# A change to a kernel

A Trainium2 kernel in raw Bass. Each change is traced through the code before it is run; then its result is given, and at the end why.

## The inputs

From the reference program:

~~~python
D_MODEL = 1024
BATCH = 1
SEQ = 512
DEPTH = 4
N_MIXERS = 3
N_FOX_LAYERS = (DEPTH + 2) // 3
N_GLA_LAYERS = (DEPTH + 1) // 3
N_GDN_LAYERS = DEPTH // 3
RMS_EPS = 1e-6
FOX_HEADS = 8
FOX_HEAD_DIM = D_MODEL // FOX_HEADS
FOX_WIDTH = FOX_HEADS * FOX_HEAD_DIM
FOX_BLOCK = 128
FOX_FGATE_BIAS = 3.0
FOX_IN_DIM = 4 * FOX_WIDTH + FOX_HEADS
GLA_HEADS = 4
GLA_KEY_DIM = D_MODEL // 2 // GLA_HEADS
GLA_VAL_DIM = D_MODEL // GLA_HEADS
GLA_WIDTH = GLA_HEADS * GLA_VAL_DIM
GLA_RANK = 16
GLA_TAU = 16.0
GLA_CHUNK = 64
GLA_IN_DIM = 2 * GLA_HEADS * GLA_KEY_DIM + 2 * GLA_WIDTH + GLA_RANK
GDN_QK_HEADS = 4
GDN_V_HEADS = 8
GDN_HEAD_DIM = D_MODEL // GDN_V_HEADS
GDN_WIDTH = GDN_V_HEADS * GDN_HEAD_DIM
GDN_CONV = 4
GDN_CHUNK = 64
GDN_CONV_DIM = 2 * GDN_QK_HEADS * GDN_HEAD_DIM + GDN_WIDTH
GDN_IN_DIM = GDN_CONV_DIM + GDN_WIDTH + 2 * GDN_V_HEADS
DEPTH_2 = 2
CHUNK = 64
Q_BLOCK = 128
N_MIXERS_2 = 2
ATTN_HEADS = 8
ATTN_HEAD_DIM = 64
ROPE_DIM = ATTN_HEAD_DIM // 4
def setup_inputs(seed=0):
    out = dict(first_inputs(seed))
    for name, value in second_inputs(seed + 1).items():
        if name != "x":
            out[name + "_2"] = value
    return out
def setup_inputs(seed=0):
    import zlib
    import numpy as np
    out = dict(_drawn_inputs(seed))
    spreads = {}
    factors = {'fox_q_gain': 8.0,
     'fox_k_gain': 8.0,
     'gla_o_gain': 3.705,
     'gdn_o_gain': 5.068,
     'attn_lambda_q1_2': 171.264,
     'attn_lambda_q2_2': 8.0,
     'attn_lambda_k2_2': 8.0,
     'attn_subln_g_2': 126.862,
     'attn_lambda_k1_2': 8.0}
    for name, (base, spread) in spreads.items():
        noise = np.random.default_rng([zlib.crc32(name.encode()), seed]).standard_normal(out[name].shape)
        drawn = base * np.exp(spread * noise) if base else spread * noise
        out[name] = jnp.asarray(drawn.astype(out[name].dtype))
    for name, factor in factors.items():
        out[name] = (out[name] * factor).astype(out[name].dtype)
    return out
~~~

## The kernel

This version passes the check below. Parts that the changes do not touch are left out, as marked.

~~~python
from contextlib import ExitStack
import concourse.bass as bass
import numpy as np
from concourse import mybir
F32 = mybir.dt.float32
F32R = mybir.dt.float32r
BF16 = mybir.dt.bfloat16
ALU = mybir.AluOpType
ACT = mybir.ActivationFunctionType
AX = mybir.AxisListType.X
P = 128
SEQ = 512
D = 1024
TT = SEQ // P
# ... lines 15 to 22 left out
GDN_QK = 4
GDN_V = 8
ATTN_HEADS = 8
CHUNK = 64
RMS_EPS = 1e-6
LN_EPS = 1e-5
ALPHA = 4 ** 0.25
NEG = -1e30
LAM_INIT = 0.8 - 0.6
# ... lines 32 to 44 stand in the diff
def head_piece(n):
    if n < 24:
        return 3 + n // 8, n // 2 % 4, n % 2
    return None
# ... lines 49 to 52 left out
SCORE_BANKS = ((0, 1), (2, 3), (4, 7))
OUT_BATCHES = (slice(24), slice(24, 28), slice(28, 32))
OTHER = (slice(CHUNK, P), slice(CHUNK))
# ... lines 56 to 68 left out
        for tt in range(TT):
# ... lines 70 to 75 left out
def lane(tt, g):
    return 2 * (tt % 2) + g
def rotary_tables():
# ... lines 79 to 81 left out
    table = np.zeros((2, P, SEQ), np.float32)
    table[0] = 1.0
    for c in range(0, P, P // 2):
        for m, sign in enumerate((-1.0, 1.0)):
            table[0, c + half * m:c + half * m + half] = np.cos(angle)
            table[1, c + half * m:c + half * m + half] = sign * np.sin(angle)
    return table
def block_masks():
    row, col = np.arange(P)[:, None], np.arange(P)[None, :]
# ... lines 91 to 97 stand in the diff
    at = dict(pair=0, full=0, filled=0, act=0, dve=0, gated=0, small=0, loads=0, rms=0, roots=0,
              squares=0, norms=0, added=0, ln=0, mixer={})
    def stage(kind, pairs=0, panels=0, full=0, filled=0, act=0, dve=0, gated=0,
              small=0, loads=0, rms=0, roots=0, squares=0, norms=0, added=0, ln=0, **more):
# ... lines 102 to 105 left out
        before = stages[-1] if stages else None
# ... lines 107 to 112 left out
        earlier = [s["norm"] for s in stages if "norm" in s]
# ... lines 114 to 136 left out
    def project(weights, layer, col, panels, rows, by, to, gated=0, sides=()):
# ... lines 138 to 180 left out
def six_mixer_stack(nc, t, out):
# ... lines 182 to 184 left out
    with ctx:
# ... lines 186 to 195 left out
        buf_a = sb("A", 96, [P, 8, SEQ])
# ... lines 197 to 257 left out
        wq = [sb(f"w_and_queries_{m}", (112, 80)[m], [P, GDN_V, 4, CHUNK]) for m in range(2)]
        k_dec = [heads(f"keys_decayed_{m}", (124, 92)[m]) for m in range(2)]
        qk_dec = [narrow(f"scores_decayed_{m}", 120 + 2 * m) for m in range(2)]
        solve_tiles = [[(heads if n == "solve_3" else narrow)(f"{n}_{parity}", at + offset) for n, offset in (
            ("cross_blocks", 0), ("inverse_transposed", 2), ("solve_1", 4), ("solve_2", 6), ("solve_3", 8), ("solve_4", 12))]
            for parity, at in enumerate((160, 64))]
        delta_state = heads("delta_state", 184)
        v_new = heads("values_new", 188)
# ... lines 266 to 272 stand in the diff
        out_norms = sb("gdn_out_norms", 198.75, [P, 4, 32])
        out_squares = sb("gdn_out_squares", 199.25, [P, P])
        selector = sb("row_selector", 192, [P, 16, P])
# ... lines 276 to 294 left out
        bank = [ctx.enter_context(nc.psum_tensor(f"bank{n}", [P, SEQ], F32)) for n in range(8)]
        def sem(name):
            return ctx.enter_context(nc.semaphore(name))
# ... lines 298 to 314 left out
        dve_step = sem("dve_own_step")
# ... lines 316 to 344 left out
        gdn = {n: sem("gdn_" + n) for n in (
            "silu", "rows", "turned", "logits", "logs", "g", "sums", "columns", "exps", "factors", "spread", "qk_ready", "keys_full",
            "keys_rows", "z_taken", "values_full", "values_rows", "selector", "out_squares", "out_means", "out_roots", "out_normed", "out_turned")}
        solve = {n: [sem(f"gdn_{n}_{q}") for q in range(4)] for n in (
# ... lines 349 to 352 left out
        def four_own(q):
            return bank[q][:, 0:4 * CHUNK].rearrange("p (a n) -> p a n", n=CHUNK)
        recur = {n: [sem(f"gdn_{n}_{g}") for g in range(2)] for n in (
            "ws", "v_new", "update", "state", "out_full", "out_free")}
        def solved(eng, g, tt, n, also=("act", "dve")):
            for name, steps in (("act", ACT_STEPS), ("dve", DVE_STEPS)):
                if n in steps and name in also:
                    eng.wait_ge(solve[name][lane(tt, g)], len(steps) * (tt // 2) + steps.index(n) + 1)
# ... lines 361 to 411 left out
        block = ctx.enter_context(nc.Block())
        @block.sync
        def _(sp):
            for tt in range(TT):
                sp.dma_start(x[:, tt], t["x"][0, tt * P:tt * P + P]).then_inc(x_loaded[tt], 16)
            def load_slot(pair, odd, parts):
                if not (isinstance(pair, int) and pair == 0):
                    sp.wait_ge(w_split, 8 * pair - 4 + 4 * odd)
                for dst, src in parts:
                    sp.dma_start(raw[:, odd][dst], src).then_inc(w_loaded[odd], 16)
            for st in stages:
# ... lines 423 to 457 left out
                if st["kind"] == "ffn_up":
                    half = COLS // 2
                    ws = [t[n][st["layer"]].rearrange("(kt p) n -> p kt n", p=P) for n in ("ffn_w_gate_2", "ffn_w_up_2")]
# ... lines 461 to 522 left out
        def _(pe):
# ... lines 524 to 563 left out
            def panel(pair, four, hi, lo, rows, wait_set, begin=dict, between=None, after_ln=False, turned=0):
                halves = 2 if between else 1
# ... lines 566 to 733 left out
            for st in stages:
# ... lines 735 to 742 left out
                if kind == "join":
# ... lines 744 to 835 left out
                    by_pair = st["norm"] in ("ln1", "ln2") and not st["last"]
# ... lines 837 to 1019 left out
                if kind == "gla":
# ... lines 1021 to 1046 left out
                    for tt in range(TT):
# ... lines 1048 to 1058 left out
                        for half in range(2):
# ... lines 1060 to 1063 left out
                            for h in range(GLA_HEADS if c else 0):
                                for m in range(2):
                                    at = (h % 2) * 256 + m * P + CHUNK * half
                                    ins = pe.matmul(bank[4 + h // 2][:, at:at + CHUNK],
# ... lines 1068 to 1070 left out
                                                    skip_group_check=True)
# ... lines 1072 to 1093 left out
                if kind == "gdn":
# ... lines 1095 to 1134 left out
                    def build(tt, g):
# ... lines 1136 to 1141 left out
                        ins.then_inc(solve["full"][lane(tt, g)], 1)
                    def products(tt, g):
                        pe.wait_ge(solve["decays"][lane(tt, g)], 3 * (tt // 2) + 2)
                        for m in range(2):
                            for i in range(2):
                                for c in range(2):
                                    at = slice(tt * P + CHUNK * c, tt * P + CHUNK * c + CHUNK)
                                    right = buf_a[:, (0 if m else GDN_QK) + 2 * g + i, at]
                                    ins = pe.matmul(bank[lane(tt, g)][halves[c], (2 * m + i) * CHUNK:(2 * m + i + 1) * CHUNK],
                                                    buf_a[:, GDN_QK + 2 * g + i, at], right, start=True, stop=True)
                        ins.then_inc(solve["full"][lane(tt, g)], 1)
                    def step(tt, g, n, left, right, flip=False):
                        if n > 1:
# ... lines 1155 to 1165 stand in the diff
                        for crossed in range(2):
                            if crossed:
                                crossings[0] += 1
                                ins.then_inc(first_quadrants, 1)
                                pe.wait_ge(first_quadrants, crossings[0])
                            for i in range(4):
                                for c, rows in enumerate(halves):
                                    d = halves[1 - c if crossed else c]
                                    at = i * P + CHUNK * c
                                    ins = pe.matmul(bank[lane(tt, g)][d, at:at + CHUNK], keys[rows, 4 * g + i, d],
                                                    solved_by[rows, 4 * g + i], start=True, stop=True)
                        ins.then_inc(solve["full"][lane(tt, g)], 1)
                    def solve_step(tt, g, n):
                        cross, inverse, x1, x2, x3, x4 = own_chunk(tt % 2)
# ... lines 1180 to 1182 left out
                        if n == 1:
                            pe.wait_ge(solve["prepared"][lane(tt, g)], 5 * (tt // 2) + 3)
# ... lines 1185 to 1216 left out
                        if n == 13:
                            step(tt, g, n, inverse, None, True)
                        if n == 14:
                            after(12)
                            step(tt, g, n, x3, x2)
                        if n == 15:
                            after(13, 14)
                            step(tt, g, n, x4, x2)
                        if n == 16:
# ... lines 1226 to 1233 stand in the diff
                        if c == 0:
                            pe.wait_ge(gdn["selector"], 1)
# ... lines 1236 to 1247 stand in the diff
                        pe.wait_ge(recur["v_new"][g], c + 1)
                        if c < 2 * TT - 1:
                            for i in range(4):
                                ins = pe.matmul(bank[6 + g][:, i * P:i * P + P], k_dec[tt % 2][rows, 4 * g + i],
                                                v_new[rows, 4 * g + i], start=True, stop=True)
                            ins.then_inc(recur["update"][g], 1)
                        for i in range(4):
                            ins = pe.matmul(bank[4 + g][OTHER[c % 2], i * P:i * P + P],
                                            qk_dec[tt % 2][rows, 4 * g + i, 0:CHUNK], v_new[rows, 4 * g + i], start=False,
                                            stop=i == 3, skip_group_check=True)
                        ins.then_inc(recur["out_full"][g], 1)
                    parts = list(GATE_PARTS)
                    for tt, g, turn in staggered():
                        if (tt, turn) == (1, 0):
                            pe.wait_ge(gdn["z_taken"], KT)
                        if turn == 0:
                            build(tt, g)
                        if turn == 1:
# ... lines 1266 to 1271 stand in the diff
                        for c, odd, k in parts[:PARTS_A_TIME]:
                            if odd == k == 0:
                                pe.wait_ge(gdn["z_taken"], c - 1)
                            piece(st["pair"] + c // 4, c % 4, odd, bank[2 + c % 2], False, k)
# ... lines 1276 to 1278 left out
        @block.scalar
        def _(act):
            steps = [0]
            def link(ins):
                steps[0] += 1
                ins.then_inc(act_step, 1)
                act.wait_ge(act_step, steps[0])
# ... lines 1286 to 1294 left out
            def load_vectors(st):
                if st["gated"]:
                    act.wait_ge(gated_low, st["gated"])
                for dst, src in prep_loads(st):
                    with nc.allow_non_contiguous_dma(reason="a few kilobytes of small vectors"):
                        act.dma_start(dst, src).then_inc(mixer_loaded, 16)
            def weights_high(pair, odd):
# ... lines 1302 to 1305 left out
                act.activation(w_hi[:, odd], raw[:, odd], ACT.Copy).then_inc(w_high, 1)
            def high(st, h):
# ... lines 1308 to 1311 left out
                act.activation(g_hi[:, h], gated_tile(st, h)[:], ACT.Copy).then_inc(gated_high, 1)
# ... lines 1313 to 1315 left out
            def inverse_root(st, norm, n_rows):
# ... lines 1317 to 1319 left out
                act.activation(y, y, ACT.Exp, scale=-0.5).then_inc(root_out, 1)
            def square_tiles(st, tiles, base=0, norm=0):
                squares = scratch(st, norm)["squares"]
                for k, src in enumerate(tiles):
# ... lines 1324 to 1328 left out
                    act.activation(o, src, ACT.Square).then_inc(squares_done, 1)
# ... lines 1330 to 1336 left out
            def side(st, name):
                for h in (int(name[-1]), int(name[-1]) + 1) if name.startswith("gla gates") else ():
                    act.wait_ge(gla["abs"], h + 1)
                    link(act.activation(gate_abs[:, h % 2], gate_abs[:, h % 2], ACT.Exp, scale=-1.0))
                    act.activation(gate_abs[:, h % 2], gate_abs[:, h % 2], ACT.Ln, bias=1.0).then_inc(gla["log"], 1)
                    act.wait_ge(gla["sums"], h + 1)
                    act.activation(decayed[:, h], gate_log[:, h % 2], ACT.Exp, scale=1 / 16.0)\
                        .then_inc(gla["decays"], 1)
                    act.activation(grown[:, h], gate_log[:, h % 2], ACT.Exp, scale=-1 / 16.0)\
# ... lines 1346 to 1353 stand in the diff
                    act.wait_ge(gdn["columns"], 1)
                    act.activation(small[:, 4], small[:, 2], ACT.Exp).then_inc(gdn["exps"], 1)
                    act.activation(small[:, 3], small[:, 3], ACT.Exp).then_inc(gdn["exps"], 1)
# ... lines 1357 to 1359 left out
            for st in stages:
                kind, nth = st["kind"], st["nth"]
                if kind in ("fill", "join"):
# ... lines 1363 to 1402 left out
                    def standardise(tt):
                        act.wait_ge(row_factors, st["ln"] + tt + 1)
                        act.activation(x[:, tt], x[:, tt], ACT.Identity, bias=soft[:, 8 + tt:9 + tt],
                                       scale=stat[:, 8 + tt:9 + tt]).then_inc(rows_ready, 1)
                    def scale_and_high(p, g):
# ... lines 1408 to 1414 left out
                        for k in range(4):
                            kt = 4 * g + k
                            ins = act.activation(work[:, kt], bank[4 * p + kt // 2][:, (kt % 2) * 2 * P:(kt % 2 + 1) * 2 * P],
                                                 ACT.Identity, bias=norm_cols[:, 1, kt:kt + 1],
                                                 scale=norm_cols[:, 0, kt:kt + 1])
# ... lines 1420 to 1485 left out
                if kind == "ffn_up":
                    def up(j, four, first=False):
# ... lines 1488 to 1493 left out
                        for m in range(2):
# ... lines 1495 to 1497 left out
                            act.activation(o, hidden[:, m], ACT.Copy).then_inc(h_high, 1)
# ... lines 1499 to 1502 left out
                if kind == "fox":
# ... lines 1504 to 1516 left out
                    def exponentials(n):
# ... lines 1518 to 1522 left out
                        act.activation(fox_probs[:, n % 2, 0:keys], bank[2 + n % 3][:, 0:keys], ACT.Exp,
                                       bias=soft[:, n % 4:n % 4 + 1], accum_out=soft[:, 4 + n % 4:5 + n % 4])\
# ... lines 1525 to 1586 left out
                if kind == "attn":
                    act.wait_ge(diff["lam_in"], 1)
                    act.activation(lam_work[:, 0:2], lam_work[:, 0:2], ACT.Exp).then_inc(diff["lam_out"], 1)
# ... lines 1590 to 1593 left out
                    def take_head(p, pos):
# ... lines 1595 to 1598 left out
                        src = bank[pos] if p == 2 else bank[(4, 7)[pos % 2]]
                        act.activation(rotary_in[:], src[:], ACT.Copy).then_inc(diff["copied"], 1)
                    def pair_exponentials(n):
                        i = n % TT
                        keys = (i + 1) * P
                        for c in range(2):
# ... lines 1605 to 1608 left out
                            src = bank[SCORE_BANKS[score_slot(n)][c]]
                            act.activation(pair_probs[:, n % 2, c, 0:keys], src[:, 0:keys], ACT.Exp,
                                           bias=soft[:, k:k + 1], accum_out=soft[:, 6 + k:7 + k])\
# ... lines 1612 to 1619 left out
                    def take_out(h):
                        act.wait_ge(diff["weighed"], TT * h + TT)
                        act.activation(buf_d[:, h], bank[5][:], ACT.Copy).then_inc(diff["out_taken"], 1)
# ... lines 1623 to 1666 left out
                if kind == "gla":
# ... lines 1668 to 1672 left out
                    for tt in range(TT):
# ... lines 1674 to 1676 left out
                        act.activation(k_rows[:, tt], bank[4 + tt % 2][:], ACT.Copy).then_inc(gla["keys_rows"], 1)
# ... lines 1678 to 1704 left out
                if kind == "gdn":
# ... lines 1706 to 1719 left out
                    for tt in range(TT):
                        act.wait_ge(gdn["keys_full"], tt + 1)
                        act.activation(key_rows[:, tt], bank[6 + tt % 2][:], ACT.Copy).then_inc(gdn["keys_rows"], 1)
                    def decays(tt, g):
                        s, four, u = solve["decays"][lane(tt, g)], slice(4 * g, 4 * g + 4), tt // 2
                        cross, inverse, x1, x2, _, x4 = own_chunk(tt % 2)
                        x3 = solve_tiles[tt % 2][4]
                        act.wait_ge(solve["prepared"][lane(tt, g)], 5 * u + 1)
                        act.activation(x2[:, four], x2[:, four], ACT.Exp, scale=-1.0).then_inc(s, 1)
                        act.activation(x3[:, four], bank[lane(tt, g)][:].rearrange("p (a n) -> p a n", n=P), ACT.Exp)\
                            .then_inc(s, 1)
                        act.wait_ge(solve["prepared"][lane(tt, g)], 5 * u + 2)
                        o = qk_dec[tt % 2][:, four, 0:CHUNK]
                        act.activation(o, o, ACT.Exp).then_inc(s, 1)
                    def take_step(tt, g, n):
                        four = slice(4 * g, 4 * g + 4)
                        act.wait_ge(solve["full"][lane(tt, g)], n_full * (tt // 2) + 2 + n)
                        if n == 2:
                            act.wait_ge(solve["prepared"][lane(tt, g)], 5 * (tt // 2) + 4)
                        cross, inverse, x1, x2, x3, x4 = own_chunk(tt % 2)
                        dst = {1: x2, 2: x3, 3: x4, 5: x1, 6: x2, 8: x3, 10: x4, 11: x1, 12: x3, 13: x4, 15: x1}
                        if n == 16:
                            act.activation(wq[tt % 2][:, four, 0::3],
                                           bank[lane(tt, g)][:].rearrange("p (a c n) -> p a c n", c=2, n=CHUNK), ACT.Copy)\
                                .then_inc(solve["act"][lane(tt, g)], 1)
# ... lines 1745 to 1750 stand in the diff
                        act.activation(u_rows[rows, tt, 4 * g:4 * g + 4],
                                       bank[4 + g][OTHER[c % 2]].rearrange("p (a n) -> p a n", n=P), ACT.Copy)\
                            .then_inc(recur["out_free"][g], 1)
                    def square_out(tt, g, i):
                        act.wait_ge(recur["out_free"][g], 2 * tt + 2)
# ... lines 1756 to 1758 left out
                        act.activation(out_squares[:], u_rows[:, tt, 4 * g + i], ACT.Square, accum_out=out_norms[:, 0, n:n + 1])\
                            .then_inc(gdn["out_squares"], 1)
                    def out_root(k):
                        u, y = [out_norms[:, m, OUT_BATCHES[k]] for m in (0, 1)]
                        act.wait_ge(gdn["out_means"], k + 1)
                        link(act.activation(y, u, ACT.Ln))
                        act.activation(y, y, ACT.Exp, scale=-0.5).then_inc(gdn["out_roots"], 1)
                    finished = [c for c, odd, k in GATE_PARTS for _ in range(odd == 1 and k == HALF - 1)]
                    at_entry = [-(-GATE_PARTS.index((c, 1, HALF - 1)) // PARTS_A_TIME) for c in finished]
                    for entry, (tt, g, turn) in enumerate(staggered()):
                        if turn == 0:
# ... lines 1770 to 1775 stand in the diff
                            square_out(tt, g, SQUARE_TURNS.index(turn))
                        if entry in at_entry:
                            c = finished[at_entry.index(entry)]
                            wait_bank(act, st, c // 4, c % 4)
                            act.activation(buf_d[:, c], bank[2 + c % 2][:], ACT.Copy).then_inc(gdn["z_taken"], 1)
                        if (tt, g, turn) == (TT - 1, 1, BUILD_TURNS):
# ... lines 1782 to 1796 left out
        def _(dve):
            steps = [0]
            def link(ins):
                steps[0] += 1
                ins.then_inc(dve_step, 1)
                dve.wait_ge(dve_step, steps[0])
            def low(st, h):
                dve.wait_ge(gated_high, st["gated"] + h + 1)
                dve.tensor_tensor(g_lo[:, h], gated_tile(st, h)[:], g_hi[:, h].bitcast(F32), ALU.subtract).then_inc(gated_low, 1)
# ... lines 1806 to 1814 left out
            def norm_rows(st, src, n_rows, count, eps, norm=0, base=0, n_squares=16):
                dve.wait_ge(squares_used, st["squares"] + base + n_squares)
                u, y, t = [scratch(st, norm)[n][0:n_rows] for n in ("mean_squares", "reciprocals", "newton")]
                dve.tensor_scalar(u, src[0:n_rows], 1.0 / count, eps, ALU.mult, ALU.add).then_inc(root_in, 1)
# ... lines 1819 to 1829 left out
            def prep(st):
                dve.wait_ge(mixer_loaded, 16 * st["loads"])
                n = {"fox": FOX_HEADS, "gla": GLA_RANK, "gdn": 2 * GDN_V}.get(st["layer_kind"])
                if n:
                    link(dve.memset(s_pair[:].bitcast(F32), 0.0))
                    link(dve.tensor_copy(s_pair[:, :, 0:n], s_raw[:, :, 0:n]))
                    dve.tensor_tensor(s_pair[:, :, 32:32 + n], s_raw[:, :, 0:n], s_pair[:, :, 0:n].bitcast(F32),
                                      ALU.subtract).then_inc(small_split, 1)
# ... lines 1838 to 1852 left out
            def side(st, name, four):
                last = bank[4 * four + 3]
                if name.endswith("logits"):
                    n = {"gla": GLA_RANK, "gdn": 2 * GDN_V}[name.split()[0]]
                    dve.wait_ge(small_full, st["small"])
# ... lines 1858 to 1866 left out
                for h in (int(name[-1]), int(name[-1]) + 1) if name.startswith("gla gates") else ():
                    x_, a_ = gate_log[:, h % 2], gate_abs[:, h % 2]
                    dve.wait_ge(gla["gates"], h + 1)
                    if h >= 2:
                        dve.wait_ge(gla["decays"], 2 * h - 2)
# ... lines 1872 to 1876 left out
                    link(dve.tensor_tensor(a_, x_, a_, ALU.subtract))
                    dve.tensor_tensor_scan(x_, resets[:], a_, 0.0, ALU.mult, ALU.add).then_inc(gla["sums"], 1)
                if name == "gdn turned":
                    a, b = [last[:, 0:64].rearrange("p (t m n) -> p m t n", t=TT, m=2)[:, m] for m in range(2)]
# ... lines 1881 to 1893 stand in the diff
                    link(dve.tensor_copy(small[:, 2], columns[:, 0:32]))
                    link(dve.tensor_copy(cum_rows[0:GDN_V], last[0:GDN_V]))
# ... lines 1896 to 1902 stand in the diff
                kind, nth = st["kind"], st["nth"]
                if kind in ("fill", "join"):
                    norm, nth_fill = st["norm"], st["filled"] // 8
# ... lines 1906 to 1945 left out
                    def transposed_low(tt):
                        if st["last"]:
                            return
                        for n in (2 * tt, 2 * tt + 1):
# ... lines 1950 to 1952 left out
                            dve.tensor_tensor(xt_lo[at], bank[n][:].rearrange("p (k n) -> p k n", k=4),
                                              xt_hi[at].bitcast(F32), ALU.subtract).then_inc(dve_freed, 1)
# ... lines 1955 to 2041 left out
                if kind == "project":
# ... lines 2043 to 2047 left out
                    for j in range(st["panels"]):
                        if j < len(st.get("sides", ())) and st["sides"][j]:
                            side(st, st["sides"][j], j % 2)
                        for b in range(4 if st.get("by", "dve") == "dve" else 0):
                            wait_bank(dve, st, j, b)
                            src = bank[4 * (j % 2) + b]
                            n = 4 * j + b
                            if to in ("A", "B", "C"):
                                dst = {"A": buf_a, "B": buf_b, "C": buf_c}[to]
                                o = c_rows[:, b, COLS * j:COLS * j + COLS] if st["rows"] else dst[:, n]
                                dve.tensor_copy(o, src[:]).then_inc(dve_freed, 1)
# ... lines 2059 to 2069 left out
                            if to == "gated conv":
# ... lines 2071 to 2073 left out
                                dve.tensor_tensor(buf_a[:, n], buf_a[:, n], src[:], ALU.mult).then_inc(dve_freed, 1)
                                dve.wait_ge(dve_freed, st["dve"] + n + 1)
                                taps(buf_b[:, n], buf_a[:, n], [cols[:, 8 * k + n:8 * k + n + 1] for k in range(3)])
                            if to == "gate G":
# ... lines 2078 to 2080 left out
                                dve.tensor_tensor(gated_conv[:], buf_b[:, n], src[:], ALU.mult).then_inc(dve_freed, 1)
# ... lines 2082 to 2206 left out
                if kind == "attn":
# ... lines 2208 to 2212 left out
                    def pair_max(n):
                        for c in range(2):
# ... lines 2215 to 2220 left out
                            src = bank[SCORE_BANKS[score_slot(n)][c]]
# ... lines 2222 to 2232 left out
                    def rotate(p, pos):
                        c, h = 4 * (p - 2) + pos, 2 * (p - 2) + pos // 2
                        dst, scale = (buf_b[:, h], 1.0) if pos % 2 else (buf_a[:, h], 64 ** -.5)
# ... lines 2236 to 2281 left out
                    for h in range(ATTN_HEADS):
# ... lines 2283 to 2290 left out
                        dve.scalar_tensor_tensor(g_lo[:, h], bank[ROW_BANKS[h % len(ROW_BANKS)]][:], cols[:, 1:2], g_hi[:, h].bitcast(F32),
                                                 ALU.mult, ALU.subtract).then_inc(gated_low, 1)
                if kind == "gla":
                    dve.wait_ge(w_used[1], st["pair"])
                    for h in range(GLA_HEADS):
                        dve.wait_ge(gla["decays"], 2 * h + 2)
# ... lines 2297 to 2309 left out
                    for c in range(7):
# ... lines 2311 to 2315 left out
                        for g in range(2):
                            dve.wait_ge(gla["update"], 2 * c + g + 1)
                            for h in (2 * g, 2 * g + 1):
                                o = slice(h * 256, h * 256 + 256)
                                src = bank[6 + g][:, (h % 2) * 256:(h % 2) * 256 + 256]
# ... lines 2321 to 2345 left out
                if kind == "gdn":
                    def wide(ap, n=P):
                        return ap.unsqueeze(2).to_broadcast([P, ap.shape[1], n])
                    def four_of(b):
                        return bank[b][:].rearrange("p (a n) -> p a n", n=P)
# ... lines 2351 to 2365 left out
                    dve.tensor_copy(small[:, 7], small[:, 4]).then_inc(gdn["factors"], 1)
                    dve.wait_ge(gdn["values_rows"], 2 * TT)
                    def paired(ap):
                        return ap.unsqueeze(2).to_broadcast([P, 2, 2, ap.shape[2]])
                    def by_pair(ap):
                        return ap.rearrange("p (a b) n -> p a b n", b=2)
                    def masked(mask):
                        return mask.unsqueeze(1).to_broadcast([P, 4, CHUNK])
                    def build(tt, g, turn):
                        four, at = slice(4 * g, 4 * g + 4), slice(tt * GDN_V + 4 * g, tt * GDN_V + 4 * g + 4)
                        kq, m = bank[lane(tt, g)][:, 0:4 * CHUNK].rearrange("p (c a n) -> p c a n", c=2, n=CHUNK), tt % 2
                        cross, inverse, x1, x2, _, x4 = own_chunk(m)
                        x3, decayed_qk = solve_tiles[m][4], qk_dec[m][:, four, 0:CHUNK]
                        u = tt // 2
                        if turn == 0:
                            dve.wait_ge(solve["full"][lane(tt, g)], n_full * (tt // 2) + 1)
                            if tt >= 2:
                                dve.wait_ge(recur["out_full"][g], 2 * (tt - 1))
                            for c, rows in enumerate(halves):
# ... lines 2385 to 2420 stand in the diff
                        if n in ACT_STEPS:
                            solved(dve, g, tt, n, ("act",))
                        if n in (1, 11):
                            o, other = (inverse if n == 1 else x2)[:, four], masked(own_identity)
                        elif n == 14:
# ... lines 2426 to 2448 stand in the diff
                            h = 4 * g + i
                            ins = dve.scalar_tensor_tensor(
                                delta_state[:, h], delta_state[:, h], chunk_decay[:, c // 2, h, c % 2:c % 2 + 1],
# ... lines 2452 to 2454 left out
                        ins.then_inc(recur["state"][g], 1)
# ... lines 2456 to 2462 left out
                    def out_normalise(tt, h0, n):
                        o, at = u_rows[:, tt, h0:h0 + n], tt * GDN_V + h0
                        dve.tensor_tensor(o, o, wide(out_norms[:, 1, at:at + n]), ALU.mult).then_inc(gdn["out_normed"], 1)
# ... lines 2466 to 2471 left out
                    for tt, g, turn in staggered():
                        if turn < BUILD_TURNS:
                            build(tt, g, turn)
                        if turn - BUILD_TURNS + 1 in DVE_STEPS:
                            take_step(tt, g, turn - BUILD_TURNS + 1)
# ... lines 2477 to 2485 stand in the diff
                                out_mean(0)
                            if turn == BUILD_TURNS + 14:
                                out_factors(0)
                                out_normalise(0, 0, 8)
                            if turn == RECURRENCE_TURNS[1]:
                                out_normalise(1, 0, 8)
                            if turn == RECURRENCE_TURNS[2]:
# ... lines 2493 to 2533 left out
~~~

## The check

Each version is built for the chip and then run in the instruction-level simulator with its race detector on. The run must end, and the outputs must be finite and agree with the reference within bounds. A version can fail by a data race, a semaphore race, a deadlock, NaN or inf, wrong values, a read of memory that it has not written, or a refusal by the build. The simulator fills memory that was never written with NaN and refuses most reads of bytes that still belong to an earlier tile.

## Change 1, to the kernel above

~~~diff
--- before.py
+++ after.py
@@ -32,13 +32,13 @@
 LAYERS = ("fox", "gla", "gdn", "fox", "attn", "ffn", "conv", "ffn")
 SWAP = [*range(8, 16), *range(8), *range(16, 32)]
 ACT_STEPS = (1, 2, 3, 5, 6, 8, 10, 11, 12, 13, 15, 16)
-DVE_STEPS = (1, 4, 7, 9, 11, 14, 17)
-LAST_STEP = 17
-BUILD_TURNS = 5
+DVE_STEPS = (1, 4, 7, 9, 11, 14)
+LAST_STEP = 16
+BUILD_TURNS = 4
 TURNS = BUILD_TURNS + LAST_STEP
 RECURRENCE_TURNS = (TURNS, TURNS + 1, TURNS + 2, TURNS + 3)
 SQUARE_TURNS = (TURNS + 4, TURNS + 5, TURNS + 6, TURNS + 7)
-TILE_TURNS = 13
+TILE_TURNS = 12
 GLA_FILLERS = {0: (2, 0), 1: (2, 1), 2: (3, 0), 3: (3, 1), 5: (4, 0), 6: (4, 1)}
 HEAD_ORDER = (0, 2, 1, 3)
 PAIRED = ((0, 0), (1, 0), (0, 1), (1, 1), (2, 0), (3, 0), (2, 1), (3, 1))
@@ -91,7 +91,8 @@
     same = row // CHUNK == col // CHUNK
     r, c = row % CHUNK, np.arange(CHUNK)[None, :]
     block = r // 16 == c // 16
-    return np.stack([np.hstack([block & (c < r), r <= c]), np.hstack([~block & (c < r), r == c]), same]).astype(np.float32)
+    return np.stack([np.hstack([-1.0 * (block & (c < r)), np.where(r <= c, 0.0, NEG)]),
+                     np.hstack([-1.0 * (~block & (c < r)), r == c]), same]).astype(np.float32)
 PREP_LOADS = {"fox": 4, "gla": 4, "gdn": 9, "attn": 7, "conv": 3}
 def plan(layers):
     stages = []
@@ -266,7 +267,7 @@
         u_rows = buf_c[:].rearrange("p (t c) (a n) -> p t (c a) n", t=TT, n=P)
         masks = sb("block_masks", 196, [P, 3, P])
         in_block, across_blocks, same_chunk = masks[:, 0, 0:CHUNK], masks[:, 1, 0:CHUNK], masks[:, 2]
-        own_tri, own_identity = masks[:, 0, CHUNK:], masks[:, 1, CHUNK:]
+        own_limit, own_identity = masks[:, 0, CHUNK:], masks[:, 1, CHUNK:]
         halves = [slice(CHUNK * c, CHUNK * c + CHUNK) for c in range(2)]
         small = sb("gate_columns", 197.5, [P, 8, 32])
         chunk_decay = sb("chunk_decay", 198.5, [P, TT, GDN_V, 2])
@@ -1155,11 +1156,9 @@
                             solved(pe, g, tt, n - 1)
                         for i in range(4):
                             for c, rows in enumerate(halves):
-                                h, o = 4 * g + i, four_own(lane(tt, g))[rows, i]
-                                if n == 17:
-                                    o = bank[lane(tt, g)][rows, i * P:i * P + P]
-                                ins = pe.matmul(o, left[rows, h], own_identity[rows] if flip else right[rows, h],
-                                                start=True, stop=True)
+                                h = 4 * g + i
+                                ins = pe.matmul(four_own(lane(tt, g))[rows, i], left[rows, h],
+                                                own_identity[rows] if flip else right[rows, h], start=True, stop=True)
                         ins.then_inc(solve["full"][lane(tt, g)], 1)
                     def keys_step(tt, g, keys, solved_by):
                         solved(pe, g, tt, 15)
@@ -1226,8 +1225,15 @@
                             after(15)
                             pe.wait_ge(solve["prepared"][lane(tt, g)], 5 * (tt // 2) + 5)
                             keys_step(tt, g, solve_tiles[tt % 2][4], x1)
-                        if n == 17:
-                            step(tt, g, n, x1, u_rows[:, tt])
+                    def solved_values(c, g):
+                        tt, rows = c // 2, halves[c % 2]
+                        if c:
+                            pe.wait_ge(recur["out_free"][g], c)
+                        pe.matmul(bank[4 + g][OTHER[c % 2], 0:CHUNK], same_chunk[0:CHUNK, CHUNK:], same_chunk[0:CHUNK, CHUNK:],
+                                  start=True, stop=False, skip_group_check=True)
+                        for i in range(4):
+                            pe.matmul(bank[4 + g][rows, i * P:i * P + P], solve_tiles[tt % 2][2][rows, 4 * g + i],
+                                      u_rows[rows, tt, 4 * g + i], start=i == 0, stop=False, skip_group_check=True)
                     def read_state(c, g):
                         tt, half = c // 2, c % 2
                         solved(pe, g, tt, 16)
@@ -1236,12 +1242,10 @@
                         else:
                             pe.wait_ge(recur["state"][g], c)
                         pe.wait_ge(solve["prepared"][lane(tt, g)], 5 * (tt // 2) + 4)
-                        if c:
-                            pe.wait_ge(recur["out_free"][g], c)
                         for i in range(4):
                             both = wq[tt % 2][:, 4 * g + i, 2 * half:2 * half + 2].rearrange("p a n -> p (a n)")
                             ins = pe.matmul(bank[4 + g][:, i * P:i * P + P], both, delta_state[:, 4 * g + i],
-                                            start=i == 0, stop=False, skip_group_check=True)
+                                            start=False, stop=False, skip_group_check=True)
                         ins.then_inc(recur["ws"][g], 1)
                     def write_state(c, g):
                         tt, rows = c // 2, slice(CHUNK * (c % 2), CHUNK * (c % 2) + CHUNK)
@@ -1266,6 +1270,8 @@
                             products(tt, g)
                         if BUILD_TURNS <= turn < TURNS:
                             solve_step(tt, g, turn - BUILD_TURNS + 1)
+                        if turn in (RECURRENCE_TURNS[0] - 1, RECURRENCE_TURNS[2]):
+                            solved_values(2 * tt + (turn == RECURRENCE_TURNS[2]), g)
                         if turn in RECURRENCE_TURNS:
                             part = RECURRENCE_TURNS.index(turn)
                             (write_state if part % 2 else read_state)(2 * tt + part // 2, g)
@@ -1346,8 +1352,8 @@
                         .then_inc(gla["decays"], 1)
                 if name == "gdn turned":
                     act.wait_ge(gdn["logits"], 1)
-                    link(act.activation(small[:, 1], small[:, 1], ACT.Exp, scale=-1.0))
-                    act.activation(small[:, 1], small[:, 1], ACT.Ln, bias=1.0).then_inc(gdn["logs"], 1)
+                    link(act.activation(small[:, 1:3], small[:, 1:3], ACT.Exp, scale=-1.0))
+                    act.activation(small[:, 1:3], small[:, 1:3], ACT.Ln, bias=1.0).then_inc(gdn["logs"], 1)
                     act.activation(vec[:, 0:32], vec[:, 0:32], ACT.Exp).then_inc(gdn["logs"], 1)
                     act.activation(small[:, 5], small[:, 5], ACT.Sigmoid).then_inc(gdn["logs"], 1)
                 if name == "gdn sums":
@@ -1745,6 +1751,11 @@
                         else:
                             act.activation(dst[n][:, four], four_own(lane(tt, g)), ACT.Copy)\
                                 .then_inc(solve["act"][lane(tt, g)], 1)
+                    def new_values(c, g):
+                        rows = halves[c % 2]
+                        act.wait_ge(recur["ws"][g], c + 1)
+                        act.activation(v_new[rows, 4 * g:4 * g + 4], bank[4 + g][rows].rearrange("p (a n) -> p a n", n=P),
+                                       ACT.Copy).then_inc(recur["v_new"][g], 1)
                     def take_out(c, g):
                         tt, rows = c // 2, slice(CHUNK * (c % 2), CHUNK * (c % 2) + CHUNK)
                         act.wait_ge(recur["out_full"][g], c + 1)
@@ -1770,6 +1781,8 @@
                             decays(tt, g)
                         if turn - BUILD_TURNS + 1 in ACT_STEPS:
                             take_step(tt, g, turn - BUILD_TURNS + 1)
+                        if turn in RECURRENCE_TURNS[0::2]:
+                            new_values(2 * tt + RECURRENCE_TURNS.index(turn) // 2, g)
                         if turn in RECURRENCE_TURNS[1::2]:
                             take_out(2 * tt + RECURRENCE_TURNS.index(turn) // 2, g)
                         if turn in SQUARE_TURNS:
@@ -1881,13 +1894,15 @@
                     dve.wait_ge(gdn["turned"], 1)
                     link(dve.tensor_tensor(by_tile(small[:, 0]), a, by_tile(vec[:, 32:64]), ALU.add))
                     link(dve.tensor_copy(by_tile(small[:, 5]), b))
+                    link(dve.scalar_tensor_tensor(small[:, 2], small[:, 5], -1.0, small[:, 5], ALU.mult, ALU.max))
+                    link(dve.tensor_scalar(small[:, 6], small[:, 5], 0.0, None, ALU.min))
                     dve.scalar_tensor_tensor(small[:, 1], small[:, 0], -1.0, small[:, 0], ALU.mult, ALU.max)\
                         .then_inc(gdn["logits"], 1)
                     dve.wait_ge(gdn["logs"], 3)
                     link(dve.scalar_tensor_tensor(small[:, 0], small[:, 0], 0.0, small[:, 1], ALU.max, ALU.add))
                     dve.scalar_tensor_tensor(small[:, 0], small[:, 0], -1.0, vec[:, 0:32], ALU.mult, ALU.mult)\
                         .then_inc(gdn["g"], 1)
-                    link(dve.tensor_scalar(small[:, 6], small[:, 5], -1.0, None, ALU.mult))
+                    link(dve.tensor_tensor(small[:, 6], small[:, 6], small[:, 2], ALU.subtract))
                 if name == "gdn sums":
                     columns = bank[4 * four + 2]
                     dve.wait_ge(gdn["sums"], 1)
@@ -1896,7 +1911,7 @@
                     dve.tensor_tensor(small[:, 3], columns[:, 32:64], small[:, 2], ALU.subtract)\
                         .then_inc(gdn["columns"], 1)
                     dve.wait_ge(gdn["exps"], 2)
-                    link(dve.tensor_tensor(small[:, 4], small[:, 4], small[:, 5], ALU.mult))
+                    link(dve.scalar_tensor_tensor(small[:, 4], small[:, 4], -1.0, small[:, 5], ALU.mult, ALU.mult))
             norm_loads = 0
             dve.wait_ge(consts, N_CONSTS)
             for st in stages:
@@ -2385,36 +2400,33 @@
                                 ins = dve.tensor_tensor(x1[rows, four], four_of(lane(tt, g))[rows, :, halves[c]],
                                                         wide(small[:, 2, at], CHUNK)[rows], ALU.subtract)
                             link(ins)
-                            dve.tensor_scalar(x2[:, four], x1[:, four], 0.0, None, ALU.max)\
-                                .then_inc(solve["prepared"][lane(tt, g)], 1)
-                            dve.tensor_scalar(decayed_qk, x1[:, four], 0.0, None, ALU.min)\
+                            dve.scalar_tensor_tensor(x2[:, four], x1[:, four], 0.0, wide(small[:, 6, at], CHUNK),
+                                                     ALU.max, ALU.subtract).then_inc(solve["prepared"][lane(tt, g)], 1)
+                            dve.scalar_tensor_tensor(decayed_qk, x1[:, four], 0.0, masked(own_limit), ALU.min, ALU.min)\
                                 .then_inc(solve["prepared"][lane(tt, g)], 1)
                         if turn == 2:
                             dve.wait_ge(solve["full"][lane(tt, g)], n_full * u + 2)
                             dve.wait_ge(solve["decays"][lane(tt, g)], 3 * u + 1)
                             link(dve.tensor_tensor(by_pair(x2[:, four]), by_pair(x2[:, four]), paired(kq[:, 0]), ALU.mult))
-                            link(dve.tensor_tensor(x2[:, four], x2[:, four], wide(small[:, 6, at], CHUNK), ALU.mult))
-                        if turn == 3:
-                            dve.wait_ge(solve["decays"][lane(tt, g)], 3 * u + 3)
-                            link(dve.tensor_tensor(by_pair(decayed_qk), by_pair(decayed_qk), paired(kq[:, 1]), ALU.mult))
                             link(dve.tensor_tensor(cross[:, four], x2[:, four], masked(across_blocks), ALU.mult))
                             dve.wait_ge(solve["prepared"][lane(tt, g)], 5 * u + 2)
                             dve.tensor_tensor(x1[:, four], x2[:, four], masked(in_block), ALU.mult)\
                                 .then_inc(solve["prepared"][lane(tt, g)], 1)
-                        if turn == 4:
+                        if turn == 3:
+                            dve.wait_ge(solve["decays"][lane(tt, g)], 3 * u + 3)
+                            link(dve.tensor_tensor(by_pair(decayed_qk), by_pair(decayed_qk), paired(kq[:, 1]), ALU.mult))
                             keys = key_rows[:, tt, 2 * g * P:(2 * g + 2) * P].rearrange("p (a n) -> p a n", n=P)
                             link(dve.tensor_tensor(by_pair(k_dec[m][:, four]), paired(keys),
                                                    by_pair(wide(small[:, 3, at])), ALU.mult))
                             dve.wait_ge(solve["decays"][lane(tt, g)], 3 * u + 2)
                             link(dve.tensor_copy(chunk_decay[:, tt, four], x3[:, four, CHUNK - 1::CHUNK]))
-                            link(dve.tensor_tensor(by_pair(wq[m][:, four, 1:3].rearrange("p a c n -> p a (c n)")),
-                                                   paired(buf_a[:, 2 * g:2 * g + 2, tt * P:tt * P + P]),
-                                                   by_pair(x3[:, four]), ALU.mult))
-                            dve.tensor_tensor(decayed_qk, decayed_qk, masked(own_tri), ALU.mult)\
+                            dve.tensor_tensor(by_pair(wq[m][:, four, 1:3].rearrange("p a c n -> p a (c n)")),
+                                              paired(buf_a[:, 2 * g:2 * g + 2, tt * P:tt * P + P]),
+                                              by_pair(x3[:, four]), ALU.mult)\
                                 .then_inc(solve["prepared"][lane(tt, g)], 1)
                     def take_step(tt, g, n):
                         four = slice(4 * g, 4 * g + 4)
-                        src = four_of(lane(tt, g)) if n == 17 else four_own(lane(tt, g))
+                        src = four_own(lane(tt, g))
                         cross, inverse, x1, x2, _, x4 = own_chunk(tt % 2)
                         x3 = solve_tiles[tt % 2][4]
                         dve.wait_ge(solve["full"][lane(tt, g)], n_full * (tt // 2) + 2 + n)
@@ -2426,23 +2438,12 @@
                             o = other = x2[:, four]
                         else:
                             o = other = inverse[:, four]
-                        if n == 17:
-                            ins = dve.tensor_copy(u_rows[:, tt, four], src)
-                        else:
-                            ins = dve.tensor_tensor(o, other, src, ALU.add)
-                        ins.then_inc(solve["dve"][lane(tt, g)], 1)
+                        dve.tensor_tensor(o, other, src, ALU.add).then_inc(solve["dve"][lane(tt, g)], 1)
                         if n == 14:
                             at = slice(tt * GDN_V + 4 * g, tt * GDN_V + 4 * g + 4)
                             keys = key_rows[:, tt, 2 * g * P:(2 * g + 2) * P].rearrange("p (a n) -> p a n", n=P)
                             dve.tensor_tensor(by_pair(x3[:, four]), paired(keys), by_pair(wide(small[:, 4, at])), ALU.mult)\
                                 .then_inc(solve["prepared"][lane(tt, g)], 1)
-                    def new_values(c, g):
-                        tt, rows = c // 2, slice(CHUNK * (c % 2), CHUNK * (c % 2) + CHUNK)
-                        four = slice(4 * g, 4 * g + 4)
-                        solved(dve, g, tt, LAST_STEP)
-                        dve.wait_ge(recur["ws"][g], c + 1)
-                        dve.tensor_tensor(v_new[rows, four], u_rows[rows, tt, four], four_of(4 + g)[rows], ALU.subtract)\
-                            .then_inc(recur["v_new"][g], 1)
                     def update(c, g):
                         dve.wait_ge(recur["update"][g], c + 1)
                         for i in range(4):
@@ -2477,9 +2478,7 @@
                         if turn in RECURRENCE_TURNS:
                             part = RECURRENCE_TURNS.index(turn)
                             c = 2 * tt + part // 2
-                            if part % 2 == 0:
-                                new_values(c, g)
-                            elif c < 2 * TT - 1:
+                            if part % 2 and c < 2 * TT - 1:
                                 update(c, g)
                         if (tt, g) == (TT - 1, 1):
                             if turn == BUILD_TURNS + 12:
~~~

### Trace

**1. The hunks.**
- Constants: `DVE_STEPS` loses 17, `LAST_STEP` 17→16, `BUILD_TURNS` 5→4, `TILE_TURNS` 13→12.
- `block_masks`: in-block and cross-block masks become negative; the triangle becomes 0 / `NEG` and is renamed `own_limit`.
- PE `step`: the n=17 output is gone, and `solved_values` is new (banks 4+g, zeros from `same_chunk`, `solve_tiles[..][2]`, `u_rows`).
- `read_state`: loses its `out_free` wait and its start flag.
- ACT: `Exp`/`Ln` cover `small[:, 1:3]`; `new_values` moves here.
- DVE gates: `small` 2 and 6 get the log-sigmoid parts; `small` 4 is negated.
- DVE `build`: beta is folded into the exponent, the limit replaces the triangle multiply, and old turns 2, 3, 4 become 2, 3.
- DVE `take_step` and the main loop: step 17 and `new_values` are removed.

**2. Turn arithmetic.** TURNS = 4+16 = 20, so the recurrence turns are 20..23 and the square turns 24..27. Tile tt+2 starts at 24 in tile tt's frame. Before it was 22..25 against 26, so the margin is the same. In tile 3's frame tile 2's squares fall at 12..15, and `out_mean(0)` is at 4+12 = 16, after them. `n_full`, `PARTS_A_TIME` and `staggered` stand in left-out lines.

**3. Is the folded beta right?** `small[:, 2]` = |b| and `small[:, 6]` = min(b,0), both linked before `logits`. ACT turns row 2 into ln(1+exp(-|b|)). After `logs` >= 3, row 6 becomes min(b,0) minus that, which is ln sigmoid(b). `x2` = max(x1,0) - row 6, and `Exp` with scale -1 gives beta·exp(-max(x1,0)). The sign that was in row 6 is now in the masks. Row 2 is overwritten by `columns` only after the linked subtract. The values agree.

**4. The limit mask.** min(min(x1,0), `own_limit`) is min(x1,0) for r<=c and -1e30 elsewhere; `Exp` gives 0 there. That equals the old triangle multiply and stays finite.

**5. Written-bits in banks 4+g.** For c=0, `same_chunk[0:64, 64:]` is all zeros. The first matmul with start clears the bits on partitions 64..127 and writes zeros to columns 0..63. Then i=0 with start clears partitions 0..63, and i=1..3 overwrite clear columns. `read_state` without start adds on rows 0..63. On 64..127 it adds to zero in columns 0..63 and overwrites the rest. The Trainium skill's PSUM page gives this bit rule per quadrant and column. For c=1 the halves swap, matching the wq order [q1, w1]. `small[:, 4]` is negative, so u + (-w)S is the old subtraction.

**6. Waits moved with `solved_values`.** c=0 runs at turn 19 after `keys_step`, which waits `solved(pe, g, tt, 15)` and `prepared` 5u+5; x1 is written at step 15. c=1 at turn 22 waits `out_free` >= 1, from `take_out(0)` at turn 21. The last, c=7, waits 7, from `take_out(6)`. x1 is rewritten by tile tt+2 only after DVE sees `out_full` >= 2(tt-1) in its own tt: tile 2 waits 2, and write_state(1) follows solved_values(1) on the PE. `v_new` is written by ACT after `ws` c+1 and read after `v_new` c+1. These close.

**7. The regrouped build turns.** Increments of `prepared` per tile: two in turn 1, one in turn 2, one in turn 3, one at n=14. That makes 5, matching the 5u offsets. What each value now covers still needs checking.
Old: turn 3 ran `link(... decayed_qk ... paired(kq[:, 1]))`, and only later issued the x1 multiply that raises `prepared` to 5u+3.
New: turn 2 ends with `dve.tensor_tensor(x1[:, four], ... masked(in_block)...)` raising it to 5u+3. Turn 3 then reads `kq[:, 1]`.

**8. Does anything overwrite `kq[:, 1]` after the value 5u+3?** `kq` is `bank[lane(tt, g)][:, 0:256]`; its half c=1 is columns 128..255, filled by `products` with m=1. PE step 1 starts with `if n == 1: pe.wait_ge(solve["prepared"][lane(tt, g)], 5 * (tt // 2) + 3)`. `step` writes `four_own(lane(tt, g))[rows, i]`, and `four_own` is `bank[q][:, 0:4 * CHUNK]`, the same columns 0..255. Heads i=2 and i=3 land exactly on columns 128..255 with start=True.

**9. By hand, tt=0, g=0.** Lane 0, u=0. DVE turn 1: `prepared` = 2. Turn 2 waits `full` >= 2 and `decays` >= 1, reads kq[:, 0] under link, and makes `prepared` = 3. PE at turn 4 (n=1) needs exactly 3, so it may write bank 0, columns 0..255. DVE turn 3 has still to wait `decays` >= 3, then read bank 0, columns 128..255. No increment after that read is needed by the PE.

**10. Does another wait order it?** `step` calls `solved` only for n > 1. `products` waits `decays` 3u+2, an ACT count that precedes the read. The DVE's own `full` >= 2 orders only the fill before the read. The next increment after the read is `prepared` 5u+4, awaited by ACT at n=2 and by `read_state`, both after step 1 has been written. A wait on the other group's lane at its n=1 also asks only for its 5u+3, from its turn 2. The lines right after 1184 are left out; the printed step-1 wait is unchanged at +3. For tt=2 (u=1) the values are 8 against 9, the same hole; so too in each lane.

**11. Consequence.** The PE write and the DVE read share a bank, quadrants and bytes with no order. The PSUM page states that such an overlap raises a collision, and that colliding reads mostly return wrong data. If the PE write lands first, the decayed q·k product takes step-1 output instead, giving wrong values as a later effect. The detector meets the unordered pair in tile 0 first.

**12. The rest.** kq[:, 0] is read under link before the increment, so that half is safe. `cross` is also linked before 5u+3. ACT's overwrite of x3 still waits 5u+4, after `chunk_decay` and wq. `small[:, 7]` copies the negated row 4; no use of it is printed.

**13. Weighing.** The arithmetic and written-bit changes hold. The moved read of `kq[:, 1]` has lost the increment that covered it, on every lane. The forecast is a data race on bank 0 at step 1 of the first tile, ahead of any value comparison.

Verdict before the run: it fails with a data race (chance of passing: 5 in 100).

### Result

The version failed with a data race.

~~~text
PsumBankConflict: PSUM bank conflict (core 0): PE WRITE(bank0) and the earlier DVE READ(bank0) both use PSUM bank 0, partitions 0-31, and nothing orders them: the earlier instruction is DVE instruction #575 and engine PE is only synchronized with DVE instructions through #574.
Prior Instruction I-16906 : DVE TensorTensor wait:S[gdn_decays_0]>=3 out=[dt.float32@scores_decayed_0_115_set:[[512, 128], [1, 256]]] in=[dt.float32@scores_decayed_0_115_set:[[512, 128], [1, 256]], dt.float32@bank0_set+128:[[512, 128], [64, 2], [0, 2], [1, 64]]] op=AluOpType.mult  update:S[dve_own_step]++1
Current Instruction I-4272 :  PE Matmult wait:S[gdn_prepared_0]>=3 out=[dt.float32@bank0_set:[[512, 64], [1, 64]]] in=[dt.float32@block_masks_131_set+192:[[384, 64], [1, 64]], dt.float32@solve_1_0_119_set:[[512, 64], [1, 64]]] start_tensor_calc=True stop_tensor_calc=True tile_size=(64, 64) tile_position=(0, 0) 
~~~

## Trying a fix

Step 8 found this fault and steps 9 and 10 place it. DVE #575 is turn 3's multiply by `kq[:, 1]`, reading from `bank0_set+128`. The PE write is solve step 1, whose `gdn_prepared_0>=3` orders DVE only through #574, the in-block multiply that now ends turn 2.

~~~diff
--- before.py
+++ after.py
@@ -2409,4 +2409,6 @@
                             dve.wait_ge(solve["decays"][lane(tt, g)], 3 * u + 1)
                             link(dve.tensor_tensor(by_pair(x2[:, four]), by_pair(x2[:, four]), paired(kq[:, 0]), ALU.mult))
+                            dve.wait_ge(solve["decays"][lane(tt, g)], 3 * u + 3)
+                            link(dve.tensor_tensor(by_pair(decayed_qk), by_pair(decayed_qk), paired(kq[:, 1]), ALU.mult))
                             link(dve.tensor_tensor(cross[:, four], x2[:, four], masked(across_blocks), ALU.mult))
                             dve.wait_ge(solve["prepared"][lane(tt, g)], 5 * u + 2)
@@ -2414,6 +2416,4 @@
                                 .then_inc(solve["prepared"][lane(tt, g)], 1)
                         if turn == 3:
-                            dve.wait_ge(solve["decays"][lane(tt, g)], 3 * u + 3)
-                            link(dve.tensor_tensor(by_pair(decayed_qk), by_pair(decayed_qk), paired(kq[:, 1]), ALU.mult))
                             keys = key_rows[:, tt, 2 * g * P:(2 * g + 2) * P].rearrange("p (a n) -> p a n", n=P)
                             link(dve.tensor_tensor(by_pair(k_dec[m][:, four]), paired(keys),
~~~

Both `kq` halves are now read under `link` before `prepared` reaches 5u+3, so step 1 on every lane follows both reads. The earlier `decays` wait closes no cycle: its third `Exp` needs only 5u+2 from turn 1. No count changes. The remaining risk is a second fault hidden by the first, in the new bank 4+g groups or in left-out turn tables; the traced waits there hold, so a pass is likelier. Chance of passing: 80 in 100.

The patched version passed the check.

The run confirms that the pair is ordered and that no later fault stops the simulator; the patched version was not run on a chip. It cures the fault. It gives up the overlap of the q·k product with step 1, since the product now completes before the increment to 5u+3 that step 1 awaits. That overlap was the fault itself, and the kernel before the change did not have it. Raising the step-1 wait to 5u+4 would also cover the read, but hold step 1 behind the key work. The forecast's "5u+2 from turn 1" is false: turn 0 raises it.

## Why change 1 failed

The rule is same bank and same 32-partition quadrant, from the message and the Trainium skill's PSUM page; the columns need not meet. The reported write covers columns 0..63 and the read 128..255, though later matmuls of the step, i=2 and i=3, also overwrite the bytes read. Before the change the read stood ahead of the third increment within one turn, under `link`, which waits for completion.

A chip could be harmed (not run): the page gives a collision error with mostly wrong reads when the accesses overlap in time, and step 1 output would replace the product if the write came first.

The trace in hindsight. The forecast of a data race was right. Steps 8 and 10 decided it.

False: step 7, "two in turn 1", and step 9, "DVE turn 1: `prepared` = 2". Both increments stand under `if turn == 0:`, so `prepared` is 2 after turn 0; the sum of 5 and the value 3 after turn 2 hold.

Steps 2, 10 and 12 leave unprinted lines open. The patched version keeps the gate arithmetic, limit mask, `solved_values` and moved `new_values`, so its pass settles those doubts for the simulator, though no run tested these hunks alone.

To carry over. When operations are regrouped around a counted semaphore, list the PSUM accesses that stand before each increment, old and new. Check that the value the other engine awaits, or some other wait ahead of its access, still orders every such access to that bank and quadrant, even at other columns.
